# A change to a kernel

A Trainium2 kernel in Tile. Each change is traced through the code before it is run; then its result is given, and at the end why.

## The inputs

From the reference program:

~~~python
D_MODEL = 1024
BATCH = 1
SEQ = 1024
DEPTH = 2
GRID_W = 64
CTX_LEN = 256
NORM_EPS = 1e-6
N_BRANCH = 3
BRANCH_W = D_MODEL // 2
NA_HEAD_DIM = 64
NA_HEADS = BRANCH_W // NA_HEAD_DIM
NA_WIN_ROWS = 8
NA_WIN_COLS = 16
GLA_HEADS = 4
GLA_DV = BRANCH_W // GLA_HEADS
GLA_DK = GLA_DV // 2
GLA_GATE_RANK = 16
GLA_GATE_TAU = 16.0
RET_HEADS = 4
RET_DV = BRANCH_W // RET_HEADS
RET_DK = RET_DV // 2
RET_DECAY_FWD = 5.0
RET_DECAY_BWD = 5.5
CHUNK = 64
ROPE_BASE = 10000.0
IN_SPLITS = (
    NA_HEADS * NA_HEAD_DIM, NA_HEADS * NA_HEAD_DIM, NA_HEADS * NA_HEAD_DIM,
    GLA_HEADS * GLA_DK, GLA_HEADS * GLA_DK, GLA_HEADS * GLA_DV, 2 * GLA_GATE_RANK,
    RET_HEADS * RET_DK, RET_HEADS * RET_DK, RET_HEADS * RET_DV,
    N_BRANCH * BRANCH_W, N_BRANCH * D_MODEL,
)
N_IN = sum(IN_SPLITS)
kernel_name = 'hybrid_na_gla_retention_prefix_dit'
_drawn_inputs = setup_inputs
def setup_inputs(seed: int = 0) -> dict:
    key = jax.random.key(seed)
    ks = jax.random.split(key, 18)
    L, D = DEPTH, D_MODEL
    nrm = lambda k, shape, s: jax.random.normal(k, shape, jnp.float32) * s
    return {
        'x': nrm(ks[0], (BATCH, SEQ, D), 1.0),
        'c': nrm(ks[1], (BATCH, D), 1.0),
        'ctx': nrm(ks[2], (BATCH, CTX_LEN, D), 1.0),
        'c_ctx': nrm(ks[3], (D,), 1.0),
        'w_mod': nrm(ks[4], (L, D, 3 * D), 0.5 * D ** -0.5),
        'b_mod': nrm(ks[5], (L, 3 * D), 0.02),
        'norm_w': 1.0 + nrm(ks[6], (L, D), 0.02),
        'w_in': nrm(ks[7], (L, D, N_IN), D ** -0.5),
        'na_q_norm': 1.0 + nrm(ks[8], (L, NA_HEAD_DIM), 0.02),
        'na_k_norm': 1.0 + nrm(ks[9], (L, NA_HEAD_DIM), 0.02),
        'na_rpb': nrm(ks[10], (L, NA_HEADS, 2 * NA_WIN_ROWS - 1, 2 * NA_WIN_COLS - 1), 0.1),
        'gla_w_gate': nrm(ks[11], (L, 2, GLA_GATE_RANK, GLA_HEADS * GLA_DK), GLA_GATE_RANK ** -0.5),
        'gla_b_gate': nrm(ks[12], (L, 2, GLA_HEADS * GLA_DK), 0.1),
        'gla_out_norm': 1.0 + nrm(ks[13], (L, GLA_HEADS * GLA_DV), 0.02),
        'ret_out_norm': 1.0 + nrm(ks[14], (L, RET_HEADS * RET_DV), 0.02),
        'w_branch': nrm(ks[15], (L, N_BRANCH, BRANCH_W, D), BRANCH_W ** -0.5),
        'w_out': nrm(ks[16], (L, D, D), D ** -0.5),
    }
def setup_inputs(seed=0):
    import zlib
    import numpy as np
    out = dict(_drawn_inputs(seed))
    spreads = {}
    factors = {'norm_w': 6.449,
     'na_q_norm': 8.0,
     'na_k_norm': 8.0,
     'na_rpb': 8.0,
     'gla_b_gate': 8.0,
     'gla_out_norm': 8.0,
     'ret_out_norm': 8.0}
    for name, (base, spread) in spreads.items():
        noise = np.random.default_rng([zlib.crc32(name.encode()), seed]).standard_normal(out[name].shape)
        drawn = base * np.exp(spread * noise) if base else spread * noise
        out[name] = jnp.asarray(drawn.astype(out[name].dtype))
    for name, factor in factors.items():
        out[name] = (out[name] * factor).astype(out[name].dtype)
    return out
~~~

## The kernel

This version passes the check below. Parts that the changes do not touch are left out, as marked.

~~~python
import math
from contextlib import ExitStack
import concourse.bass as bass
import concourse.tile as tile
from concourse import mybir
from concourse._compat import with_exitstack
F32 = mybir.dt.float32
F32R = mybir.dt.float32r
U8 = mybir.dt.uint8
AF = mybir.ActivationFunctionType
ALU = mybir.AluOpType
AX = mybir.AxisListType
PSUM = bass.MemoryType.PSUM
DRAM = bass.MemoryType.DRAM
P = 128
D = 1024
KD = 8
NLAT = 1024
NCTX = 256
NTOK = NLAT + NCTX
LT = NLAT // P
NT = NTOK // P
DEPTH = 2
EPS = 1e-6
BIG = 1.0e30
# ... lines 26 to 31 stand in the diff
    return {8: 9, 9: 0}.get(c, c + 1 if c < 7 else None)
def _next_b(c):
    return None if c == 0 else c - 1
class Drv:
    def __init__(self):
        self.workers, self.lanes = [], []
        self.late, self.later, self.tail = [], [], []
        self.evq, self.evq_next = [], []
        self.gemm = None
        self.loader = None
        self.mult = 1.0
        self.n = 0
    def spawn(self, gen):
        w = {"g": gen, "done": False}
        self.workers.append(w)
        return w
    def lane(self, gen):
        w = {"g": gen, "done": False}
        self.lanes.append(w)
        return w
    def defer(self, fn):
        self.later.append(fn)
    @staticmethod
    def _adv(ws):
        for w in list(ws):
            try:
                next(w["g"])
            except StopIteration:
                w["done"] = True
                ws.remove(w)
    def slot(self, gemm=True):
# ... lines 63 to 84 left out
def hybrid_kernel(ctx: ExitStack, tc: tile.TileContext, A: dict, out: bass.AP):
    nc = tc.nc
    ctx.enter_context(tc.manual_schedule())
    pe, ve, sc, gp = nc.tensor, nc.vector, nc.scalar, nc.gpsimd
    drv = Drv()
    def dma(dst, src):
        nc.sync.dma_start(dst, src)
    def fv(ap):
        return ap.bitcast(F32)
    pc = ctx.enter_context(tc.tile_pool(name="pc", bufs=1))
# ... lines 95 to 100 left out
    def const(name, shape, dt=F32):
        t = pc.tile(list(shape), dt, tag=name, name=name)
        dma(t, A[name])
        return t
    ident = const("ident", [P, P])
    eps_t = pc.tile([P, 1], F32, tag="eps_t", name="eps_t")
    ve.memset(eps_t, EPS)
    mhalf = pc.tile([P, 4], F32, tag="mhalf", name="mhalf")
# ... lines 109 to 113 left out
    def stg(name, dt=F32):
        return pst.tile([P, 512], dt, tag="w2", name=name)
    class Act:
        def __init__(self, name, pools, kd, ntok, dt=F32R, parts=2):
            pools = list(pools)
            self.kd, self.parts, self.ready, self.turn, self.slot = kd, parts, 0, 0, 0
            self.t = {}
            for tb, (t0, n) in enumerate(blocks(ntok)):
                per = 2048 // n
                units = [(x, k) for x in range(parts) for k in range(kd)]
# ... lines 124 to 128 left out
        def get(self, x, k, t0, n):
            tl, j = self.t[(t0 // 512, x, k)]
            o = t0 % 512
            return tl[:, j, o:o + n]
# ... lines 133 to 139 left out
    csi = pc.tile([P, KD, 2], F32, tag="csi", name="csi")
    cfm = pc.tile([P, KD, 2], F32, tag="cfm", name="cfm")
    dma(cfm, A["c_fm"])
    sc.activation(csi, cfm, AF.Tanh, scale=0.5)
    ve.scalar_tensor_tensor(csi, csi, 1.0, cfm, op0=ALU.add, op1=ALU.mult)
    ve.tensor_scalar(csi, csi, 0.5, None, op0=ALU.mult)
    s_fm, sh_fm = [], []
    for l in range(DEPTH):
        s_fm.append(pc.tile([P, KD, 2], F32, tag=f"s_fm{l}", name=f"s_fm{l}"))
        sh_fm.append(pc.tile([P, KD, 2], F32, tag=f"sh_fm{l}", name=f"sh_fm{l}"))
    def mod_mm(pmw, l, c0, nh, ahead, evac):
        wm = A["w_mod"][l].rearrange("(k p) c -> p k c", p=P)
        items = [(hf, k) for hf in range(nh) for k in range(KD)]
        wts = []
        for i in range(len(items) + ahead):
            if i < len(items):
# ... lines 156 to 158 left out
                wts.append(wt)
# ... lines 160 to 170 left out
    def mod_ss(l, pm, pmw, ahead=1):
        bm = pm.tile([P, 2, KD], F32, tag="bm", name="bm")
        dma(bm, A["b_mod_fm"][l])
        nw = pm.tile([P, KD], F32, tag="nw", name="nw")
        dma(nw, A["norm_w_fm"][l])
# ... lines 176 to 192 left out
        ve.tensor_scalar(s_fm[l], s_fm[l], 1.0, None, op0=ALU.add)
        ve.tensor_tensor(s_fm[l], s_fm[l], nw.unsqueeze(2).to_broadcast([P, KD, 2]), op=ALU.mult)
# ... lines 195 to 201 left out
    def norm_tile(mk, layer, t, src, h, pn):
        v = 0 if t < LT else 1
        xt, junk = mk()
# ... lines 205 to 207 left out
        while t > 1 and layer == 0 and (drv.loader is None or h.turn < t - 2):
            yield
            yield
        ss = pn.tile([P, 3], F32, tag="ss", name="ss", bufs=4)
        sc.activation(junk, xt, AF.Square, accum_out=ss[:, 0:1])
        gp.tensor_scalar(ss[:, 1:2], ss[:, 0:1], 1.0 / D, EPS, op0=ALU.mult, op1=ALU.add)
        gp.tensor_tensor(ss[:, 2:3], ss[:, 1:2], mhalf[:, 0:1], op=ALU.pow)
        yield
        yield
        while t and not (mod_ready[layer] and h.turn >= t - 1):
            yield
            yield
        ve.tensor_scalar(xt, xt, ss[:, 2:3], None, op0=ALU.mult)
# ... lines 221 to 223 left out
        while not (mod_ready[layer] and h.turn == t and drv.n > h.slot):
            yield
            yield
        h.turn, h.slot = t + 1, drv.n
        yield
        pts = []
        for g in range(2):
# ... lines 231 to 234 left out
            pts.append(pt)
        yield
        hfs = [stg(f"hf{g}").rearrange("p (k t) -> p k t", k=4) for g in range(2)]
        for j in range(4):
            sc.activation(hfs[0][:, j, :], pts[0][:, j, :], AF.Identity,
# ... lines 240 to 242 left out
        for g, cp, eng in ((1, ve.tensor_copy, ve), (0, sc.copy, gp)):
            hi, lo = h.span(0, 4 * g, 4, t * P, P), h.span(1, 4 * g, 4, t * P, P)
            cp(hi, hfs[g])
            eng.tensor_tensor(lo, hfs[g], fv(hi), op=ALU.subtract)
        h.ready = t + 1
    class Group:
        def __init__(self, parts, kd):
            self.parts, self.kd = parts, kd
            self.w = sum(n for _, n in parts)
            self.hi, self.lo, self.raw = [], [], []
            self.done = False
# ... lines 254 to 258 left out
    def add_group(parts, kd):
        g = Group(parts, kd)
        for k0 in range(0, kd, 4):
            halves.append((g, k0))
        return g
    prog = {"conv": 0, "dma": 0}
    def load_raw():
# ... lines 266 to 269 left out
        for src, w in g.parts:
            dma(raw[:, :, o:o + w], src.rearrange("(k p) c -> p k c", p=P)[:, k0:k0 + 4, :])
            o += w
        g.raw.append(raw)
        prog["dma"] += 1
    def conv():
# ... lines 276 to 281 left out
        sc.copy(hi[:, :, :w], raw[:, :, :w])
        for i in range(2):
            ks = slice(2 * i, 2 * i + 2)
            gp.tensor_tensor(lo[:, ks, :w], raw[:, ks, :w], fv(hi[:, ks, :w]), op=ALU.subtract)
        g.hi.append(hi)
        g.lo.append(lo)
        prog["conv"] += 1
    def loader():
        wait = 0
        while prog["conv"] < len(halves):
# ... lines 292 to 297 left out
            if n < prog["dma"] and wait == 0 and (n < 4 or halves[n - 4][0].done):
                conv()
            yield
    def need(g):
        while len(g.hi) < g.kd // 4:
# ... lines 303 to 323 left out
    def fm_unit(g, m, act, t0, nn, evac):
        ps = psg("fm")
        cs = m * P
        yield from mms(ps[:, :nn], nn,
                       ((lambda k: g.h(k, cs, P), lambda k: act.get(0, k, t0, nn)),
                        (lambda k: g.h(k, cs, P), lambda k: act.get(1, k, t0, nn)),
                        (lambda k: g.l(k, cs, P), lambda k: act.get(0, k, t0, nn))), g.kd)
        drv.evq_next.append(lambda: evac(m, t0, nn, ps[:, :nn]))
        if end_unit():
            yield
    def tm_unit(g, act, t, evac):
        ps = psg("tm")
        w = g.w
        yield from mms(ps[:, :w], w,
                       ((lambda k: act.get(0, k, t * P, P), lambda k: g.h(k, 0, w)),
                        (lambda k: act.get(0, k, t * P, P), lambda k: g.l(k, 0, w)),
                        (lambda k: act.get(1, k, t * P, P), lambda k: g.h(k, 0, w))), g.kd)
        drv.evq_next.append(lambda: evac(t, ps[:, :w]))
# ... lines 342 to 344 left out
    def any_copy(dst, src):
# ... lines 346 to 348 left out
        else:
            sc.copy(dst, src)
    def lane_join(ws):
        while any(not w["done"] for w in ws):
            yield
    xcur = [A["x"][t * P:(t + 1) * P, :] for t in range(LT)] + [A["ctx"][t * P:(t + 1) * P, :] for t in range(2)]
    L = []
    for layer in range(DEPTH):
        last = layer == DEPTH - 1
        nt_out = LT if last else NT
        w_in = A["w_in"][layer]
# ... lines 360 to 367 left out
        G["nqk"] = [add_group(wcols(p * P, P) + wcols(512 + p * P, P), KD) for p in range(4)]
        G["g"] = [add_group(wcols(5152 + 256 * i, 256), KD) for i in range(12)]
        G["z"] = {zi: add_group(wcols(3616 + 256 * zi, 256), KD) for zi in (2, 3, 4, 5, 0, 1)}
        G["wb"] = {br: [add_group([(A["w_branch"][layer, br][:, 256 * i:256 * i + 256], 256)], 4) for i in range(4)]
                   for br in BR_ORDER}
        G["wo"] = [add_group([(A["w_out"][layer][:, 256 * i:256 * i + 256], 256)], KD) for i in range(4)]
        d = {"G": G, "nt": nt_out, "ntok": nt_out * P, "last": last}
        def dt_(nm, shape, layer=layer):
            return dr.tile(list(shape), F32, tag=f"{nm}_{layer}", name=f"{nm}_{layer}")
        d["o"] = [dt_(f"o{i}", [512, NTOK]) for i in range(3)]
        d["b"] = [dt_(f"b{i}", [512, NTOK]) for i in range(3)]
        d["g"] = dt_("gd", [3, D, NTOK])
        d["ret"] = dt_("ret", [NTOK, 1024])
        d["gla"] = dt_("gla", [NTOK, 544])
        d["gq"] = dt_("gq", [256, NTOK])
        d["gk"] = dt_("gk", [256, NTOK])
        d["nv"] = dt_("nv", [NTOK, 512])
        d["nq"] = dt_("nq", [512, NTOK])
        d["nk"] = dt_("nk", [512, NTOK])
        d["A"] = dt_("A", [NT, P, 512])
        d["done"] = {}
# ... lines 389 to 402 stand in the diff
        yield
        yield
        ve.tensor_tensor(on, osb.rearrange("p (h d) -> p h d", h=4), ss[:, 8:12].unsqueeze(2).to_broadcast([P, 4, P]), op=ALU.mult)
        yield
        pt = psa("post_t", (P, 4, P))
        for h in range(4):
            pe.transpose(pt[:, h, :], on[:, h, :], ident)
        yield
        of = stg("pof")
        ve.tensor_tensor(of.rearrange("p (h t) -> p h t", h=4), pt, gain.unsqueeze(2).to_broadcast([P, 4, P]), op=ALU.mult)
        drv.defer(lambda: dma(o_d.rearrange("(h d) t -> d h t", d=P)[:, :, c * P:(c + 1) * P], of.rearrange("p (h t) -> p h t", h=4)))
    def load_gain(pool, key, layer):
        g = pool.tile([P, 4], F32, tag="gain", name="gain", bufs=1)
        dma(g, A[key][layer])
        ve.tensor_scalar(g, g, 0.25, None, op0=ALU.mult)
        return g
    def state_step(S, lohi, c, n, scal):
        for h in range(4):
            hs = slice(h * P, (h + 1) * P)
            ve.scalar_tensor_tensor(S[lohi, n, hs], S[lohi, c, hs], scal(h), S[lohi, n, hs], op0=ALU.mult, op1=ALU.add)
    LO, HI = slice(0, 64), slice(64, 128)
    def put_state(S, pu, c):
        if _next_f(c) is not None:
            sc.copy(S[LO, _next_f(c), :], pu[LO, :])
        if _next_b(c) is not None:
            sc.copy(S[HI, _next_b(c), :], pu[HI, :])
    def retention(layer):
        d = L[layer]
        with tc.tile_pool(name=f"ret{layer}", bufs=2) as pr, tc.tile_pool(name=f"retc{layer}", bufs=1) as prc:
            def rc(name, shape):
                t = prc.tile(list(shape), F32, tag=name, name=name)
                dma(t, A[name])
# ... lines 435 to 455 left out
            def phase1(c):
# ... lines 457 to 469 left out
                gp.tensor_tensor(k2.rearrange("p (h x) d -> p h x d", h=4),
# ... lines 471 to 484 left out
            for c in [8, 9] + list(range(8)):
                ws.append(drv.spawn(phase1(c)))
# ... lines 487 to 492 left out
            def phase2(c):
# ... lines 494 to 510 left out
                sc.copy(qkT, p1)
                q2T = pr.tile([P, 2, 2, P], F32, tag="q2T", name="q2T", bufs=2)
                for x in range(2):
                    xs = slice(64 * x, 64 * x + 64)
                    for dd_ in range(2):
                        ve.tensor_tensor(q2T[64 * dd_:64 * dd_ + 64, :, x, :], p1[xs, 0:2, :], r_qt[xs, :, dd_, :], op=ALU.mult)
                yield
                pats = [psa("ret_att") for _ in range(2)]
                for i in range(2):
                    for x in range(2):
                        hp = slice(x * 64, x * 64 + 64)
                        pe.matmul(pats[x][:, i * P:(i + 1) * P], qkT[hp, 2 + i, :], qkT[hp, i, :], start=True, stop=True)
                yield
                att = pr.tile([P, 2, 2, P], F32, tag="att", name="att", bufs=1)
                for x in range(2):
                    ve.tensor_tensor(att[:, :, x, :], pats[x][:, 0:256].rearrange("p (i t) -> p i t", i=2),
                                     r_dec.rearrange("p (i x) t -> p i x t", x=2)[:, :, x, :], op=ALU.mult)
                yield
                po = psa("ret_o")
                for h in range(4):
                    hs = slice(h * P, (h + 1) * P)
                    pe.matmul(po[:, hs], att[:, h // 2, h % 2, :], v[:, hs], start=True, stop=False)
# ... lines 533 to 539 stand in the diff
                yield
            yield from lane_join(ws)
            drv.mult = 1.0
# ... lines 543 to 548 stand in the diff
                return t
            tri = lcst("g_tri", [P, 2, P])
            gmask = plc.tile([P, 6, P], U8, tag="gmask", name="gmask")
            for i in range(2):
                gmf = pl.tile([P, 3, P], F32, tag="eq", name="gmf", bufs=2)
                dma(gmf, A["g_mask"][:, 3 * i:3 * i + 3, :])
                ve.tensor_copy(gmask[:, 3 * i:3 * i + 3, :], gmf)
            gcol = lcst("g_col", [P, 12])
            wgt = plc.tile([98, 512], F32R, tag="wgt", name="wgt")
            wgr, wgh = stg("wgr"), stg("wgh", F32R)
            dma(wgr[0:98], A["gla_wg"][layer])
            ve.tensor_copy(wgh[0:98], wgr[0:98])
            ve.tensor_tensor(wgr[0:98], wgr[0:98], fv(wgh[0:98]), op=ALU.subtract)
            ve.tensor_scalar(wgt, fv(wgh[0:98]), gcol[0:98, 6:7], None, op0=ALU.mult)
            ve.scalar_tensor_tensor(wgt, wgr[0:98], gcol[0:98, 7:8], fv(wgt), op0=ALU.mult, op1=ALU.add)
            gain = load_gain(plc, "gla_gain", layer)
            s_pm, s_mp = gcol[:, 2:3], gcol[:, 3:4]
            m10, m01, m12, m21 = gcol[:, 0:1], gcol[:, 1:2], gcol[:, 4:5], gcol[:, 5:6]
            km = gcol[:, 8:10]
            one = gcol[:, 10:11]
            S = plc.tile([P, NT, 512], F32, tag="S", name="Sg")
            ve.memset(S[LO, 8, :], 0.0)
            ve.memset(S[HI, 9, :], 0.0)
            dec = plc.tile([P, NT, 4], F32, tag="dec", name="dec")
            gTs = []
            for i in range(2):
                gT = plc.tile([98, P], F32R, tag=f"gT{i}", name=f"gT{i}")
                ve.tensor_copy(gT[96:98, :], gcol[96:98, 10:11].to_broadcast([2, P]))
                gTs.append(gT)
# ... lines 578 to 581 left out
            def phase1(c, i):
                g32 = pl.tile([P, 32], F32, tag="g32", name="g32", bufs=2)
# ... lines 584 to 593 left out
                ve.tensor_tensor(gT[32:64, :], ptg[0:32, 0:P], fv(gT[0:32, :]), op=ALU.subtract)
# ... lines 595 to 598 left out
                e1 = pl.tile([P, 512], F32, tag="eq", name="e1", bufs=2)
                la = pl.tile([P, 512], F32, tag="ek", name="la", bufs=2)
                sc.activation(e1, pla, AF.Abs)
                ve.tensor_scalar(la, pla, 0.0, None, op0=ALU.min)
                sc.activation(e1, e1, AF.Exp, scale=-1.0)
                sc.activation(e1, e1, AF.Ln, bias=one)
                kd_ = pl.tile([P, 4, P], F32, tag="kd", name="kd", bufs=2)
                load_dup(kd_, d["gk"], c)
                yield
                yield
                ve.tensor_tensor(la, la, e1, op=ALU.subtract)
                yield
                pcu = psa("gla_cum", (P, 4, P))
                for h in range(4):
                    for dd_ in range(2):
                        pe.matmul(pcu[64 * dd_:64 * dd_ + 64, h, :], la[:, h * P + 64 * dd_:h * P + 64 * dd_ + 64],
                                  tri[:, dd_, :], start=True, stop=True)
                yield
                Ac = pl.tile([P, 4, P], F32, tag="Ac", name="Ac1", bufs=2)
                sc.copy(Ac, pcu)
                drv.defer(lambda: dma(d["A"][c], Ac.rearrange("p h t -> p (h t)")))
# ... lines 620 to 626 stand in the diff
                vt = pl.tile([P, 512], F32, tag="v", name="vt1", bufs=2)
                dma(vt, d["gla"][c * P:(c + 1) * P, 0:512])
                yield
                yield
                ve.tensor_tensor(dd, dd, kd_, op=ALU.mult)
                yield
                yield
                yield
                ptk = psa("gla_kt", (P, 4, P))
                for h in range(4):
                    pe.transpose(ptk[:, h, :], dd[:, h, :], ident)
                yield
                kt = pl.tile([P, 4, P], F32, tag="att", name="kt", bufs=2)
                ve.tensor_copy(kt, ptk)
                yield
                pu = psa("gla_u")
                for h in range(4):
                    hs = slice(h * P, (h + 1) * P)
                    pe.matmul(pu[:, hs], kt[:, h, :], vt[:, hs], start=True, stop=True)
                yield
# ... lines 647 to 652 stand in the diff
                ws.append(drv.spawn(phase1(c, i)))
                yield
                yield
            yield from lane_join(ws)
            for c in range(8, 0, -1):
                state_step(S, HI, c, _next_b(c), lambda h: dec[HI, c, h:h + 1])
# ... lines 659 to 665 stand in the diff
                kd_ = pl.tile([P, 4, P], F32, tag="kd", name="kd2", bufs=2)
                load_dup(kd_, d["gk"], c)
                qd = pl.tile([P, 4, P], F32, tag="qd", name="qd", bufs=2)
                load_dup(qd, d["gq"], c)
                yield
                yield
                ash = pl.tile([P, 4, P], F32, tag="ash", name="ash", bufs=1)
                ve.tensor_copy(ash[LO, :, 1:P], Ac[LO, :, 0:P - 1])
                ve.tensor_copy(ash[HI, :, 1:P], Ac[HI, :, 1:P])
                att = pl.tile([P, 4, P], F32, tag="att", name="att", bufs=2)
                def view(t, L2):
# ... lines 677 to 696 stand in the diff
                    sc.activation(E_, E_, AF.Exp)
                    ev = view(E_, 2 * Lh)
                    eq_ = pl.tile([P, 4, P], F32, tag="eq", name="eq", bufs=2)
                    ek_ = pl.tile([P, 4, P], F32, tag="ek", name="ek", bufs=2)
                    eq, qv = view(eq_, 2 * Lh), view(qd, 2 * Lh)
                    rsc, lsc = (m12, m21) if lv == 6 else (m10, m01)
                    if lv == 6:
                        ve.tensor_tensor(view(ek_, 2), view(kd_, 2), km.unsqueeze(1).to_broadcast([P, nb, 2]), op=ALU.mult)
                    else:
                        ve.tensor_tensor(ek_, E_, kd_, op=ALU.mult)
                    ve.scalar_tensor_tensor(eq[:, :, Lh:], ev[:, :, Lh:], rsc, qv[:, :, Lh:], op0=ALU.mult, op1=ALU.mult)
                    ve.scalar_tensor_tensor(eq[:, :, :Lh], ev[:, :, :Lh], lsc, qv[:, :, :Lh], op0=ALU.mult, op1=ALU.mult)
                    if i == 5:
                        vt = pl.tile([P, 512], F32, tag="v", name="vt", bufs=2)
                        dma(vt, d["gla"][c * P:(c + 1) * P, 0:512])
                    if i == 6:
                        qi = pl.tile([P, 4, P], F32, tag="qi", name="qi", bufs=1)
                        sc.activation(qi, Ac, AF.Exp, scale=s_pm)
                        ve.tensor_tensor(qi, qi, qd, op=ALU.mult)
# ... lines 716 to 719 left out
                    drv_evac = (lv, pl_)
                    def merge(lv=lv, pl_=pl_):
                        if lv == 6:
                            sc.copy(att, pl_)
                        else:
                            ve.copy_predicated(att, gmask[:, lv, :].unsqueeze(1).to_broadcast([P, 4, P]), pl_)
                    if i + 1 < len(LV):
                        drv.evq.append(merge)
                    else:
                        yield
                        merge()
                yield
                po = psa("gla_o")
                for h in range(4):
                    hs = slice(h * P, (h + 1) * P)
                    pe.matmul(po[:, hs], att[:, h, :], vt[:, hs], start=True, stop=False)
                    pe.matmul(po[:, hs], qi[:, h, :], S[:, c, hs], start=False, stop=True)
                yield
                yield from post(pl, po, gain, d["o"][1], c)
            ws = []
# ... lines 740 to 748 stand in the diff
        with tc.tile_pool(name=f"na{layer}", bufs=2) as pn:
            ws = []
            vts = {}
            def load_v(p):
                vw = pn.tile([P, 16, P], F32, tag="vw", name="vw", bufs=2)
                vcx = pn.tile([P, 2, P], F32, tag="vcx", name="vcx", bufs=2)
                vts[p] = vw, vcx
                nv = d["nv"][:, p * P:(p + 1) * P]
                for j in range(4):
                    dma(vw[0:4 * NCOL[j], j * 4:j * 4 + 4, :],
                        nv[0:NLAT, :].rearrange("(g c r) d -> (c r) g d", g=4, r=4)[4 * COL0[j]:4 * COL0[j] + 4 * NCOL[j], :, :])
                    yield
                dma(vcx, nv[NLAT:NTOK, :].rearrange("(c p) d -> p c d", p=P))
            def heads(p):
                drv.mult = NA_M0
                vw, vcx = vts[p]
                def split(hd, t0, nn):
                    hs = slice(64 * hd, 64 * hd + 64)
                    os = slice(64 - 64 * hd, 128 - 64 * hd)
                    pieces = []
                    for src, dst, on in ((d["nk"], ks[hd], True), (d["nq"], qs[hd], t0 < ntok)):
                        if on:
                            st = stg("nsp")
                            dma(st[:, :nn], src[p * P + 64 * hd:p * P + 64 * hd + 64, t0:t0 + nn].unsqueeze(0).to_broadcast([2, 64, nn]))
                            pieces.append((st, dst[:, t0:t0 + nn]))
                    yield
                    yield
                    for st, dst in pieces:
                        sc.copy(dst, st[:, :nn])
                    yield
                    yield
                    ve.tensor_tensor(kl[hs, t0:t0 + nn], pieces[0][0][hs, :nn], fv(pieces[0][1][hs]), op=ALU.subtract)
                    for st, dst in pieces[1:]:
                        ve.tensor_tensor(dst[os], st[os, :nn], fv(dst[os]), op=ALU.subtract)
# ... lines 783 to 786 left out
                for t0, nn in blocks(NTOK):
                    for hd in range(2):
                        sp.append(drv.spawn(split(hd, t0, nn)))
# ... lines 790 to 809 left out
                def soft1(pss, win, bias):
# ... lines 811 to 813 left out
                    if win is not None:
                        nw = 12 * NCOL[win[1]]
                        ve.tensor_tensor_reduce(P_[:, 0:nw], psw[:, :nw], bias[:, :nw], 1.0, -3.0e38, ALU.add, ALU.max,
                                                accum_out=st[:, 0:1])
                        ve.tensor_reduce(st[:, 1:2], psc[:, 0:256], axis=AX.X, op=ALU.max)
                        ve.tensor_scalar(st[:, 2:3], st[:, 0:1], st[:, 1:2], -1.0, op0=ALU.max, op1=ALU.mult)
                        sc.activation(P_[:, nw:nw + 256], psc[:, 0:256], AF.Exp, bias=st[:, 2:3], accum_out=st[:, 4:5])
                        sc.activation(P_[:, 0:nw], P_[:, 0:nw], AF.Exp, bias=st[:, 2:3], accum_out=st[:, 3:4])
                    else:
                        ve.tensor_reduce(st[:, 1:2], psc[:, 0:256], axis=AX.X, op=ALU.max)
                        ve.tensor_scalar(st[:, 2:3], st[:, 1:2], -1.0, None, op0=ALU.mult)
                        sc.activation(P_[:, 0:256], psc[:, 0:256], AF.Exp, bias=st[:, 2:3], accum_out=st[:, 5:6])
# ... lines 826 to 845 left out
                def evac_t(hd, pts, win):
# ... lines 847 to 850 left out
                    if win is not None:
# ... lines 852 to 854 left out
                        for i in range(3):
                            ch.append((vw[0:cw, j * 4 + half + i, hs], PT[0:cw, i * P:(i + 1) * P]))
                    sc.copy(PT[:, 384:640], ptc[:, 0:256])
                    for i in range(2):
                        ch.append((vcx[:, i, hs], PT[:, 384 + i * P:384 + (i + 1) * P]))
                    return ch
                def pair(qc, win, dst, after):
                    bts = [None, None]
                    if win is not None:
# ... lines 864 to 866 left out
                        bsrc = A["na_bm"][layer, 2 * p:2 * p + 2, half] if j in (1, 2) else A["na_be"][layer, 2 * p:2 * p + 2, half, j // 3]
# ... lines 868 to 893 left out
                    sc.copy(dst, pv.rearrange("d (r c) -> d r c", c=16) if win is not None else pv)
                    if after is not None:
                        drv.defer(after)
                for half in range(2):
                    oN = stg("oN")
                    for j in range(4):
# ... lines 900 to 904 left out
                        ws.append(drv.spawn(pair((half * 4 + j) * P, (half, j), dst, after)))
# ... lines 906 to 909 left out
                if not last:
                    oN = stg("oNc")
                    for cb in range(2):
# ... lines 913 to 916 left out
                        ws.append(drv.spawn(pair(NLAT + cb * P, None, oN[:, cb * P:(cb + 1) * P], after)))
# ... lines 918 to 924 left out
        drv.mult = 1.0
    def spill_tm(dst, c0, w):
        def f(t, ps):
            st = stg("st_tm")
# ... lines 929 to 931 left out
    def spill_nv(dst, c0):
        lat = dst[0:NLAT, :].rearrange("(g c r) d -> g r c d", g=4, r=4)
        def f(t, ps):
            st = stg("st_nv")
# ... lines 936 to 942 left out
    def spill_fm(dst, scale):
        def f(m, t0, nn, ps):
            st = stg("st_fm")
            sc.activation(st[:, :nn], ps, AF.Copy, scale=scale)
            drv.defer(lambda: dma(dst[m * P:(m + 1) * P, t0:t0 + nn], st[:, :nn]))
        return f
    blks = []
    def projections(layer):
        d = L[layer]
        while "h" not in d:
# ... lines 953 to 955 left out
        def tm(g, n, evac):
            need(g)
            for t in range(n):
                while h.ready <= t:
                    yield
                yield from tm_unit(g, h, t, evac)
            g.done = True
        def tm2(ga, gb, n, ea, eb):
# ... lines 964 to 968 left out
            for x, i in order:
                while h.ready < min(i + (2 if i else 1), n):
# ... lines 971 to 973 left out
                yield from tm_unit((ga, gb)[x], h, i, (ea, eb)[x])
                if (x, i) == (0, n - 1):
                    ga.done = True
            gb.done = True
        def fm(g, ns, evac):
            need(g)
            for m in range(g.w // P):
                for t0, nn in blocks(ns[m]):
                    yield from fm_unit(g, m, h, t0, nn, evac)
            g.done = True
        yield from tm2(G["ret"][0], G["ret"][1], NT, spill_tm(d["ret"], 256, 256), spill_tm(d["ret"], 512, 256))
        yield from tm(G["ret"][2], NT, spill_tm(d["ret"], 768, 256))
        yield from tm(G["ret"][3], nt, spill_tm(d["ret"], 0, 256))
        d["done"]["ret"] = True
        yield from fm(G["gla"][0], [NTOK] * 2, spill_fm(d["gk"], 1.0))
        yield from tm(G["gla"][1], NT, spill_tm(d["gla"], 0, 272))
        yield from tm(G["gla"][2], NT, spill_tm(d["gla"], 272, 272))
        yield from fm(G["gla"][3], [ntok] * 2, spill_fm(d["gq"], 0.125))
        d["done"]["gla"] = True
# ... lines 993 to 999 stand in the diff
        ve.tensor_scalar(qkw[:, 0:1], qkw[:, 0:1], -0.0625, None, op0=ALU.mult)
        ve.tensor_scalar(qkw[:, 1:2], qkw[:, 1:2], -0.5, None, op0=ALU.mult)
        def qk_evac(p):
            def f(m, t0, nn, ps):
# ... lines 1004 to 1013 stand in the diff
                    sc.activation(sq[:, :nn], rs[:, :nn], AF.Square)
                    yield
                    yield
                    ve.scalar_tensor_tensor(rs[:, :nn], raw[:, :nn], qkw[:, m:m + 1], rs[:, :nn], op0=ALU.mult, op1=ALU.mult)
                    ve.scalar_tensor_tensor(sq[:, :nn], pm_[:, :nn], eps_t, sq[:, :nn], op0=ALU.add, op1=ALU.mult)
                    if m == 0 and t0 < NLAT:
                        o_, i_, s_ = (u[:, :nn] for u in (raw, rs, sq))
                        for j in range(4):
                            ve.scalar_tensor_tensor(o_.rearrange("p (j r c) -> p j r c", j=4, c=16)[:, j],
                                                    s_.rearrange("p (r j c) -> p j r c", j=4, c=16)[:, j], -3.0,
                                                    i_.rearrange("p (r j c) -> p j r c", j=4, c=16)[:, j], op0=ALU.add, op1=ALU.mult)
                    elif t0 < NLAT:
                        o_, i_, s_ = (u[:, :nn] for u in (raw, rs, sq))
                        for j in range(2):
                            ve.scalar_tensor_tensor(o_.rearrange("p (g c r) -> p g r c", g=2, r=4)[:, j],
                                                    s_.rearrange("p (g r c) -> p g r c", g=2, r=4)[:, j], -3.0,
                                                    i_.rearrange("p (g r c) -> p g r c", g=2, r=4)[:, j], op0=ALU.add, op1=ALU.mult)
                    else:
                        ve.scalar_tensor_tensor(raw[:, :nn], sq[:, :nn], -3.0, rs[:, :nn], op0=ALU.add, op1=ALU.mult)
                    dst = d["nq"] if m == 0 else d["nk"]
# ... lines 1034 to 1039 stand in the diff
        yield
        d["done"]["nqk"] = True
        def g_evac(gi):
            def f(m, t0, nn, ps):
                st = stg("st_g")
                sc.activation(st[:, :nn], ps, AF.Tanh, scale=0.5)
                r = gi * 256 + m * P
                drv.defer(lambda: dma(d["g"][r // D, r % D:r % D + P, t0:t0 + nn], st[:, :nn]))
            return f
        for gi in range(12):
            yield from fm(G["g"][gi], [ntok] * 2, g_evac(gi))
        def z_evac(zi):
            def f(m, t0, nn, ps):
                r = zi * 256 + m * P
                br, ro = r // 512, r % 512
                ot = stg("ot")
                dma(ot[:, :nn], d["o"][br][ro:ro + P, t0:t0 + nn])
                st = stg("st_z")
                sc.activation(st[:, :nn], ps, AF.Tanh, scale=0.5)
                ve.scalar_tensor_tensor(st[:, :nn], st[:, :nn], 1.0, ps, op0=ALU.add, op1=ALU.mult)
                def w():
                    yield
                    yield
                    if br == 2:
                        bt = d["bact"][2]
                        ve.tensor_tensor(st[:, :nn], st[:, :nn], ot[:, :nn], op=ALU.mult)
                        hi, lo = bt.get(0, ro // P, t0, nn), bt.get(1, ro // P, t0, nn)
                        sc.copy(hi, st[:, :nn])
                        gp.tensor_tensor(lo, st[:, :nn], fv(hi), op=ALU.subtract)
                    else:
                        gp.tensor_tensor(st[:, :nn], st[:, :nn], ot[:, :nn], op=ALU.mult)
# ... lines 1071 to 1073 left out
        for zi in (2, 3, 4, 5, 0, 1):
            if zi == 4:
                d["want_E"] = True
                while not d.get("E"):
                    yield
            yield from fm(G["z"][zi], [ntok] * 2, z_evac(zi))
        d["done"]["z"] = True
    def merge(layer):
# ... lines 1082 to 1085 left out
        y = Act(f"y{layer}", [U] * 5, KD, ntok, dt=F32, parts=1)
        bact = d["bact"]
        bact[1] = Act(f"bg{layer}", [U] * 5, 4, ntok)
        def load_b(br):
            pend = []
            for t0, nn in blocks(ntok) + [(None, 0)]:
                for k in range(4 if t0 is not None else 2):
                    if t0 is not None:
                        rb = stg("rb")
                        dma(rb[:, :nn], d["b"][br][k * P:(k + 1) * P, t0:t0 + nn])
                        pend.append((rb, k, t0, nn))
                    if len(pend) > 2 or t0 is None:
                        rb_, k_, u0, un = pend.pop(0)
                        hi, lo = bact[br].get(0, k_, u0, un), bact[br].get(1, k_, u0, un)
                        sc.copy(hi, rb_[:, :un])
                        ve.tensor_tensor(lo, rb_[:, :un], fv(hi), op=ALU.subtract)
                    yield
                    yield
        def unit(g, br, bi, m, t0, nn):
            mt = m
            gt = stg("gt")
# ... lines 1107 to 1110 left out
            yield from mms(ps[:, :nn], nn,
                           ((lambda k: g.h(k, cs, P), lambda k: b.get(0, k, t0, nn)),
                            (lambda k: g.h(k, cs, P), lambda k: b.get(1, k, t0, nn)),
                            (lambda k: g.l(k, cs, P), lambda k: b.get(0, k, t0, nn))), 4)
            def ev():
                ysl = y.get(0, mt, t0, nn)
# ... lines 1117 to 1120 left out
                if bi == 1:
                    gp.tensor_tensor(ysl, ysl, gt[:, :nn], op=ALU.add)
                else:
                    ya = d["yact"]
                    hi, lo = ya.get(0, mt, t0, nn), ya.get(1, mt, t0, nn)
                    gp.tensor_tensor(gt[:, :nn], ysl, gt[:, :nn], op=ALU.add)
                    def w():
                        yield
                        yield
                        sc.copy(hi, gt[:, :nn])
                        yield
                        yield
                        ve.tensor_tensor(lo, gt[:, :nn], fv(hi), op=ALU.subtract)
                    drv.spawn(w())
            drv.evq_next.append(ev)
# ... lines 1136 to 1138 left out
        for bi, br in enumerate(BR_ORDER[:2]):
            if bi == 1:
                while not w1["done"]:
# ... lines 1142 to 1144 left out
            for mg in range(4):
# ... lines 1146 to 1150 left out
                g.done = True
        while not w1["done"]:
            yield
        d["yact"] = Act(f"yy{layer}", [U] * 7 + [Ep] + [U] * 2, KD, ntok)
        for t0, nn in blocks(ntok):
            for m in range(8):
# ... lines 1157 to 1159 left out
                if t0 + nn == ntok and m % 2:
                    g.done = True
        ya, gbc = d["yact"], d["gbc"]
        def evac(gi):
            def pre(t):
                xt = stg("xo")
                dma(xt[:, :256], d["x"][t][:, 256 * gi:256 * gi + 256])
                return xt
            def f(t, ps, xt):
                st = stg("st_o")
                ve.tensor_tensor(st[:, :256], ps, gbc[0 if t < LT else 1][:, 256 * gi:256 * gi + 256], op=ALU.mult)
                gp.tensor_tensor(st[:, :256], st[:, :256], xt[:, :256], op=ALU.add)
                dst = out[t * P:(t + 1) * P, :] if last else xnew[t]
                def store():
                    dma(dst[:, 256 * gi:256 * gi + 256], st[:, :256])
                    if gi == 3 and not last:
                        d["xready"].append(t)
# ... lines 1177 to 1179 left out
        for gi in range(4):
# ... lines 1181 to 1186 left out
            g.done = True
    def attention_lane(layer):
        d = L[layer]
        for key, fn in (("ret", retention), ("gla", gla), ("nqk", na)):
            while not d["done"].get(key):
# ... lines 1192 to 1195 left out
        while not d.get("want_E"):
# ... lines 1197 to 1205 left out
        with tc.tile_pool(name=f"modw{layer}", bufs=2) as pmw, tc.tile_pool(name=f"modp{layer}", bufs=1) as pm:
            yield from lane_join([drv.spawn(mod_gate(layer, pmw, gate_sb))])
            for v, gb in enumerate(d["gbc"]):
                sel = pm.tile([98, P], F32, tag=f"sel{v}", name=f"sel{v}")
                dma(sel, A["g_sel"][v])
                for q in range(2):
                    ob = stg("ob")
                    dma(ob, A["b_mod"][layer, 2048 + 512 * q:2560 + 512 * q].partition_broadcast(P))
# ... lines 1214 to 1228 left out
    def start_lane():
        with tc.tile_pool(name="st0", bufs=1) as ps0, tc.tile_pool(name="st0w", bufs=6) as ps0w:
            h = Act("h0", [U] * 10, KD, NTOK)
            def mk():
                return (ps0.tile([P, D], F32, tag="xt", name="xt", bufs=6), ps0.tile([P, D], F32, tag="junk", name="junk"))
# ... lines 1234 to 1236 left out
            while len(ws) < NT:
# ... lines 1238 to 1247 left out
                if (n > 13 and not ws) or (n > 18 and len(ws) < h.turn + 5):
                    ws.append(drv.spawn(norm_tile(mk, 0, len(ws), xcur[len(ws)], h, ps0)))
# ... lines 1250 to 1252 left out
    def next_norm():
        d = L[0]
        while "xready" not in d:
            yield
        ep, tag = d["E"]
        with tc.tile_pool(name="nrm1", bufs=1) as pn1:
# ... lines 1259 to 1262 left out
            for t in range(NT):
                while t >= len(d["xready"]):
# ... lines 1265 to 1267 left out
                ws.append(drv.spawn(norm_tile(mk, 1, t, xnew[t], L[1]["h"], pn1)))
# ... lines 1269 to 1272 left out
    def stream():
        for layer in range(DEPTH):
            yield from projections(layer)
            while not L[layer].get("mod_done"):
# ... lines 1277 to 1282 left out
    drv.gemm = stream()
    drv.lane(start_lane())
    while drv.slot() or drv.lanes or not drv.idle():
        pass
    L[1]["es"].close()
def _tables():
# ... lines 1289 to 1294 left out
    T["blk_mean"] = bm
# ... lines 1296 to 1324 left out
    for h in range(4):
        for dd in range(2):
            rqt[64 * (h % 2):64 * (h % 2) + 64, h // 2, dd, :] = rq[None, :, 2 * h + dd]
# ... lines 1328 to 1334 left out
    for lv in range(6):
        gm[:, lv, :] = (x >= (64 >> lv)) & (x < (128 >> lv))
# ... lines 1337 to 1357 left out
def _na_bias(rpb):
# ... lines 1359 to 1363 left out
    for half in range(2):
# ... lines 1365 to 1370 left out
        for j in (0, 1, 3):
# ... lines 1372 to 1377 left out
            row.append(b.reshape(DEPTH, 8, P, 3, 4, NCOL[j]).swapaxes(4, 5).reshape(DEPTH, 8, P, -1))
        res.append(row)
    be = np.stack([np.stack([res[h][0], res[h][2]], axis=2) for h in range(2)], axis=2)
# ... lines 1381 to 1418 left out
~~~

## The check

Each version is built for the chip and then run in the instruction-level simulator with its race detector on. The run must end, and the outputs must be finite and agree with the reference within bounds. A version can fail by a data race, a semaphore race, a deadlock, NaN or inf, wrong values, a read of memory that it has not written, or a refusal by the build. The simulator fills memory that was never written with NaN and refuses most reads of bytes that still belong to an earlier tile. Tile gives a tile its slot at its first write; tiles of one tag take their slots in the order in which the code first writes them, while other ready work may be reordered; a deadlock over slots is found when the kernel is built.

## Change 1, to the kernel above

~~~diff
--- before.py
+++ after.py
@@ -26,6 +26,8 @@
 RET_G = [[math.exp(128.0 * math.log1p(-(2.0 ** -(off + h)))) for h in range(4)] for off in (5.0, 5.5)]
 COL0 = (0, 8, 24, 40)
 NCOL = (24, 32, 32, 24)
+RT_M = 1.5
+GL_M = (1.0, 1.0, 1.0)
 NA_M0, NA_M1 = 0.4, 0.65
 BR_ORDER = (2, 1, 0)
 def _next_f(c):
@@ -389,14 +391,13 @@
         L.append(d)
     xnew = [dr.tile([P, D], F32, tag=f"xn{t}", name=f"xn{t}") for t in range(NT)]
     def post(pool, ops, gain, o_d, c):
-        junk = pool.tile([P, P], F32, tag="pjunk", name="pjunk", bufs=1)
         ss = pool.tile([P, 12], F32, tag="pss", name="pss", bufs=2)
         on = pool.tile([P, 4, P], F32, tag="pon", name="pon", bufs=1)
         osb = stg("posb")
         def squares():
             sc.copy(osb, ops)
             for h in range(4):
-                sc.activation(junk, ops[:, h * P:(h + 1) * P], AF.Square, accum_out=ss[:, h:h + 1])
+                sc.activation(on[:, h, :], ops[:, h * P:(h + 1) * P], AF.Square, accum_out=ss[:, h:h + 1])
             gp.tensor_scalar(ss[:, 4:8], ss[:, 0:4], 1.0 / P, EPS, op0=ALU.mult, op1=ALU.add)
             gp.tensor_tensor(ss[:, 8:12], ss[:, 4:8], mhalf, op=ALU.pow)
         drv.tail.append(squares)
@@ -533,7 +534,7 @@
                     pe.matmul(po[:, hs], q2T[:, h // 2, h % 2, :], S[:, c, hs], start=False, stop=True)
                 yield
                 yield from post(pr, po, gain, d["o"][2], c)
-            drv.mult = 1.5
+            drv.mult = RT_M
             ws = []
             for c in range(d["nt"]):
                 ws.append(drv.spawn(phase2(c)))
@@ -543,6 +544,7 @@
     def gla(layer):
         d = L[layer]
         with tc.tile_pool(name=f"gla{layer}", bufs=2) as pl, tc.tile_pool(name=f"glac{layer}", bufs=1) as plc:
+            d["sqp"] = plc
             def lcst(name, shape, dt=F32, src=None):
                 t = plc.tile(list(shape), dt, tag=name, name=name)
                 dma(t, A[name] if src is None else src)
@@ -620,7 +622,7 @@
                 lst = pl.tile([P, 4], F32, tag="lst", name="lst", bufs=2)
                 ve.tensor_copy(lst[LO, :], Ac[LO, :, P - 1])
                 ve.tensor_copy(lst[HI, :], Ac[HI, :, 0])
-                dd = pl.tile([P, 4, P], F32, tag="dd", name="dd_u", bufs=3)
+                dd = pl.tile([P, 4, P], F32, tag="dd", name="dd_u", bufs=2)
                 ve.tensor_tensor(dd, Ac, lst.unsqueeze(2).to_broadcast([P, 4, P]), op=ALU.subtract)
                 sc.activation(dec[:, c, :], lst, AF.Exp, scale=s_pm)
                 sc.activation(dd, dd, AF.Exp, scale=s_mp)
@@ -647,6 +649,7 @@
                 put_state(S, pu, c)
                 if c != 8 and _next_f(c) is not None:
                     state_step(S, LO, c, _next_f(c), lambda h: dec[LO, c, h:h + 1])
+            drv.mult = GL_M[0]
             sc.preload_act_table_set("natural_log_exp_and_others")
             ws = []
             for i, c in enumerate([8, 9] + list(range(8))):
@@ -659,7 +662,6 @@
                 if c % 2:
                     yield
             LV = (6, 0, 1, 2, 3, 4, 5)
-            drv.mult = 1.0
             def phase2(c):
                 Ac = pl.tile([P, 4, P], F32, tag="Ac", name="Ac2", bufs=2)
                 dma(Ac.rearrange("p h t -> p (h t)"), d["A"][c])
@@ -677,20 +679,20 @@
                     return t.rearrange("p h t -> p (h t)").rearrange("p (b l) -> p b l", l=L2)
                 def mk_dd(lv):
                     Lh = 64 >> lv
-                    dd = pl.tile([P, 4, P], F32, tag="dd", name="dd", bufs=3)
+                    dd = pl.tile([P, 4, P], F32, tag="dd", name="dd", bufs=2)
                     nb = 512 // (2 * Lh)
                     av, dv = view(Ac, 2 * Lh), view(dd, 2 * Lh)
                     rv = view(ash, 2 * Lh)[:, :, Lh:Lh + 1].to_broadcast([P, nb, Lh])
                     gp.tensor_tensor(dv[:, :, Lh:], av[:, :, Lh:], rv, op=ALU.subtract)
                     gp.tensor_tensor(dv[:, :, :Lh], rv, av[:, :, :Lh], op=ALU.subtract)
                     return dd
-                dds = [mk_dd(lv) for lv in LV[:2]]
+                dds = [mk_dd(lv) for lv in LV[:1]]
                 yield
                 vt = None
                 for i, lv in enumerate(LV):
                     yield
-                    if i + 2 < len(LV):
-                        dds.append(mk_dd(LV[i + 2]))
+                    if i + 1 < len(LV):
+                        dds.append(mk_dd(LV[i + 1]))
                     Lh = 64 >> lv
                     nb = 512 // (2 * Lh)
                     E_ = dds[i]
@@ -740,9 +742,12 @@
             for c in range(d["nt"]):
                 ws.append(drv.spawn(phase2(c)))
                 for _ in range(8):
+                    drv.mult = GL_M[2] if d["done"].get("nqk") else GL_M[1]
                     yield
             yield from lane_join(ws)
             drv.mult = 1.0
+            while not d["done"].get("nqk"):
+                yield
     def na(layer):
         d = L[layer]
         ntok, last = d["ntok"], d["last"]
@@ -993,7 +998,11 @@
         for i in range(2):
             yield from tm(G["nv"][i], NT, spill_nv(d["nv"], 256 * i))
         if layer == 0:
-            blks.append(const("blk_mean", [P, P]))
+            blkf = stg("blk")
+            dma(blkf[:, :P], A["blk_mean"])
+            blkr = pc.tile([P, P], F32R, tag="blk_mean", name="blk_mean")
+            ve.tensor_copy(blkr, blkf[:, :P])
+            blks.append(blkr)
         blk = blks[0]
         qkw = pc.tile([P, 2], F32, tag=f"qkw{layer}", name=f"qkw{layer}")
         dma(qkw, A["na_qkw"][layer])
@@ -1004,10 +1013,16 @@
                 raw, sq, rs = stg("nraw"), stg("nsq"), stg("nrs")
                 sc.copy(raw[:, :nn], ps)
                 sc.activation(sq[:, :nn], raw[:, :nn], AF.Square)
+                parts = [d["sqp"].tile([P, 512], F32R, tag=f"sq{x}", name=f"nsq{x}")[:, :nn] for x in range(2)]
+                sc.copy(parts[0], sq[:, :nn])
+                gp.tensor_tensor(parts[1], sq[:, :nn], fv(parts[0]), op=ALU.subtract)
                 def w():
                     yield
+                    yield
+                    yield
                     pm_ = psa("na_ms")
-                    pe.matmul(pm_[:, :nn], blk, sq[:, :nn], start=True, stop=True)
+                    for x in range(2):
+                        pe.matmul(pm_[:, :nn], blk, parts[x], start=x == 0, stop=x == 1)
                     yield
                     sc.activation(rs[:, :nn], pm_[:, :nn], AF.Ln, bias=eps_t)
                     sc.activation(rs[:, :nn], rs[:, :nn], AF.Exp, scale=-0.5)
@@ -1034,6 +1049,8 @@
                     drv.defer(lambda: dma(dst[p * P:(p + 1) * P, t0:t0 + nn], raw[:, :nn]))
                 drv.spawn(w())
             return f
+        while "sqp" not in d:
+            yield
         for p in range(4):
             yield from fm(G["nqk"][p], [ntok, NTOK], qk_evac(p))
         yield
~~~

### Trace

1. The hunks in order.
   - RT_M and GL_M are new constants.
   - post: tag `pjunk` goes, and the Square output lands in `on[:, h, :]`.
   - retention: 1.5 becomes RT_M, the same number.
   - gla: `d["sqp"] = plc`; tag `dd` goes from 3 to 2 slots in both phases; look-ahead of mk_dd drops from two to one; drv.mult is set from GL_M; a wait for `nqk` stands before the pools close.
   - projections: blk_mean becomes F32R through a staged copy; two F32R parts, tags `sq0` and `sq1`, come from plc (bufs=1); the mean matmul becomes two; there are two more yields and a wait for "sqp".

2. post. Does using `on` as Square output clash with the later product? `squares` writes `on[:, h, :]` on ScalarE through drv.tail, and `ve.tensor_tensor(on, osb..., ...)` overwrites it after. `on` is not read between. The product reads `ss[:, 8:12]`, which descends from the accumulators of those same activations, and Tile tracks the write after write. Shape [P, 128] per head matches the old junk. `on` has one slot, so the next chunk's Square must follow this chunk's transposes. In gla, chunks start 8 yields apart and post runs over few yields. This closes there.

3. mk_dd with two slots. At i=0, `dds` holds lv 6; mk_dd(LV[1]) makes the second tile. At i=1, mk_dd(LV[2]) needs the slot of dds[0], whose exp and products were traced at i=0. At i=3 dds[4] takes the slot of dds[2]. At i=6, `i + 1 < len(LV)` is false, and dds[6] was made at i=5. Live tiles are dds[i] and dds[i+1], two in two slots. The old code held three in three, so the demand per slot is no higher when chunks adjoin. `ash` is now last read at i=5 instead of i=4, one slot later, which still precedes i=6. The index `E_ = dds[i]` is always filled.

4. dd in phase1 with two slots. Chunks are spawned with two yields between. With `dd` first written at worker step x, `ve.tensor_tensor(dd, dd, kd_...)` falls at x+2 and the transposes at x+5. If workers step once per slot, chunk two writes its `dd` at x+2 and chunk three at x+4. On that assumption chunk three wants the slot of chunk one, one slot before its transposes are traced. Is that a cycle? The transposes of chunk one need only the product at x+2, which stands earlier on VectorE, and a PSUM tile `gla_kt`. At x+5 the oldest worker presumably goes first, so they stand ahead of the `gla_cum` matmuls that need later VectorE results. In that case VectorE stalls and is then released. One link stays unseen: whether GEMM matmuls of slot x+4 wait for an evacuation behind `sc.activation(dd, dd, ...)` on ScalarE. Drv.slot and the PSUM counts are left out.

5. The same kind of demand would then appear elsewhere in phase1. `vt` has two slots, is loaded at x and last read by `pu` at x+7, so on the same assumption up to four chunks want it. That would be a DMA waiting on SP rather than VectorE, so it does not by itself close step 4.

6. sq0 and sq1 have one slot each. Evacuation n writes them; the matmuls come after three yields. If evacuation n+1 comes sooner, `sc.copy(parts[0], ...)` waits for a matmul traced later. A unit of 512 columns is 24 matmuls; the last block of 256 columns takes half that time. With `mms` yielding inside a unit, a 512-wide unit is likely two slots or more, and the 256-wide one may be shorter than three. ScalarE then stalls for PE work a slot or two ahead. If a gla matmul in between needs a ScalarE result behind the stalled copy, a cycle arises. If the scheduler moves other ready work ahead, it does not. The lines of `mms`, `end_unit` and `slot` are left out, so this stays an open risk and not a finding.

7. Does plc outlive the parts? The wait `while not d["done"].get("nqk")` stands inside the with block. "nqk" is set two yields after the last unit, whereas the last matmuls come three yields after an evacuation that itself runs a slot later. If gla were already idle, the pool could close before those matmuls are traced. How long is gla? phase1 spawns take 20 yields, and phase2 takes 8 yields per chunk over 10 or 8 chunks, 64 to 80 plus the tail. nqk has 24 units in layer 0, some 40 slots, preceded by nv. By this estimate nqk ends well inside phase2, which the choice of `GL_M[2]` also reflects. The hazard is possible, not probable.

8. Can "sqp" hang the GEMM stream? It is set at the start of gla, which needs "gla" done and retention finished. Both are upstream of the waiting loop: `d["done"]["gla"] = True` stands before nv. gla then waits for nqk, and nqk for sqp that gla has already set. No circle.

9. Operands of the mean. `blkr` is written by `ve.tensor_copy(blkr, blkf[:, :P])` after its DMA. parts[0] is a rounded F32R copy; parts[1] is written by GpSimd from SBUF operands only, so the PSUM ban on GpSimd is not touched. The Trainium skill's PSUM page says the first matmul of a group clears the bits of its bank and the following one adds; `start=x == 0, stop=x == 1` does that over one bank, at most 512 columns. hi plus lo restores the square to near fp32, and a mean of 1/64 is exact under rounding. `sq` is overwritten by the square of rs only after the matmul that consumed the parts, and Tile orders it after both part writers.

10. nq and nk are stored two yields later than before. na first reads p=0, whose rows were stored long before p=3 ended. pm_ is still read by the later VectorE op, as before.

11. Space: gla loses 2 KiB (dd) and 512 bytes (pjunk) and gains 4 KiB, net 1.5 KiB per partition. The total cannot be formed from the printed lines.

12. Weighing: no certain fault was found. The riskiest access is the single-slot `sq0`/`sq1` pair against its delayed matmuls, then dd_u with two slots; either would show as a slot deadlock at the build. No printed line settles the single-slot parts; for `dd_u`, should its write stall, the product at x+2 standing before it closes the printed part. The forecast is a pass, with a deadlock the main alternative.

Verdict before the run: it passes the check (chance of passing: 60 in 100).

### Result

The version deadlocked.

~~~text
DeadlockException: Deadlock detected!
Tile nsq0_5463 (needed by I-5465, InstTensorCopy from kernel.py::1017) is waiting for a slot of tag 'sq0' of pool 'glac0' (bufs=1); all of that tag's slots are held by nsq0_5418.
If the tiles on a line above must be live at the same time, raise bufs= for their tag or give some of them another tag.
  line 1432, in kernel: with tile.TileContext(nc) as tc:
~~~

## Trying a fix

Step 6 found it: I-5465, `sc.copy(parts[0], ...)`, needs the one `sq0` slot for nsq0_5463, while nsq0_5418 awaits matmuls three yields after its copy. Writes and matmuls must share one worker step. Step 4's `dd_u` write also moves one yield later.

~~~diff
--- before.py
+++ after.py
@@ -623,4 +623,5 @@
                 ve.tensor_copy(lst[LO, :], Ac[LO, :, P - 1])
                 ve.tensor_copy(lst[HI, :], Ac[HI, :, 0])
+                yield
                 dd = pl.tile([P, 4, P], F32, tag="dd", name="dd_u", bufs=2)
                 ve.tensor_tensor(dd, Ac, lst.unsqueeze(2).to_broadcast([P, 4, P]), op=ALU.subtract)
@@ -629,5 +630,4 @@
                 vt = pl.tile([P, 512], F32, tag="v", name="vt1", bufs=2)
                 dma(vt, d["gla"][c * P:(c + 1) * P, 0:512])
-                yield
                 yield
                 ve.tensor_tensor(dd, dd, kd_, op=ALU.mult)
@@ -1014,11 +1014,9 @@
                 sc.copy(raw[:, :nn], ps)
                 sc.activation(sq[:, :nn], raw[:, :nn], AF.Square)
-                parts = [d["sqp"].tile([P, 512], F32R, tag=f"sq{x}", name=f"nsq{x}")[:, :nn] for x in range(2)]
-                sc.copy(parts[0], sq[:, :nn])
-                gp.tensor_tensor(parts[1], sq[:, :nn], fv(parts[0]), op=ALU.subtract)
                 def w():
                     yield
-                    yield
-                    yield
+                    parts = [d["sqp"].tile([P, 512], F32R, tag=f"sq{x}", name=f"nsq{x}")[:, :nn] for x in range(2)]
+                    sc.copy(parts[0], sq[:, :nn])
+                    gp.tensor_tensor(parts[1], sq[:, :nn], fv(parts[0]), op=ALU.subtract)
                     pm_ = psa("na_ms")
                     for x in range(2):
~~~

Each worker now traces both matmuls before another can write `sq0` or `sq1`. In phase1, chunk three writes `dd_u` at x+5, after the older chunk one's transposes there, so two slots suffice if workers step once per slot. No space is added. PE now waits on ScalarE and GpSimd work of its own step; a hidden stall on `w2` or a weight load could still close a cycle, and the total space is unseen. A pass is likelier than not. Chance of passing: 66 in 100.

The patched version passed the check.

The run confirms that the patched version builds and agrees with the reference; it was not run on a chip. The patch cures the fault, keeps the two-part mean, and gives up two added yields and the overlap of the part writes with earlier steps. "Writes and matmuls must share one worker step" is too strong: more slots could also serve. The `dd_u` hunk was not tested alone and is not proven.

## Why change 1 failed

The rule that decides the case: a slot passes to the next tile of its tag only after the last reader of the tile before, so with `bufs=1` that reader has to stand in the code before the next first write, or at least not depend on it. The message bears it out: it finds the one slot of `sq0` held by the earlier tile. Before the change the matmul read `sq` from `stg`, one yield after the evacuation, so no single-slot tile lay in between. The remaining links of the circle are not shown, and the lines of `mms` and `slot` that set how far apart two evacuations fall are left out.

On a chip. The build stops while the instructions are being ordered, so no program exists and nothing reaches a chip.

The trace in hindsight. Step 6 reached the place but left it open, and step 12 forecast a pass. Step 6 took a 512-wide unit as "likely two slots or more" and let "If the scheduler moves other ready work ahead, it does not" count as an escape. The kernel enters `tc.manual_schedule()`, whose effect no printed line gives, so reordering could not be counted on.

The 256-wide unit is enough: with three yields from copy to matmul, an evacuation one Drv slot later puts the new write before the old read. The three yields are printed and the shorter 256-wide unit is in step 6's own estimate, so step 6 could have compared them against one slot.

Step 4 made that comparison for `dd_u`: if workers step once per slot, with two slots the third write at x+4 precedes the transposes at x+5. The failing build's message does not name that tag, and whether its two slots alone would deadlock is not shown. The patched version keeps both slots and moves the write by one yield.

The parts still come from plc. They are now written one yield after the evacuation and read in the same step, two yields sooner than before.

Step 9's "1/64" rests on table lines that are left out.

To carry over. When a change stages per-unit data in a tag of n slots and reads it some yields later, compare the yields from a tile's first write to the first write of the nth tile after it with those up to its own last read; if that later write stands in the code before the read that frees the slot, look for a path by which that read needs the stalled engine.
